# A change to a kernel

A Trainium2 kernel in Tile for eight cores. Each change is traced through the code before it is run; then its result is given, and at the end why.

## The inputs

From the reference program:

~~~python
D_MODEL = 1024
BATCH = 1
SEQ = 256
DEPTH = 2
N_HEADS = 16
HEAD_DIM = D_MODEL // N_HEADS
CONV_WIDTH = 31
D_FF = ((8 * D_MODEL // 3) + 127) // 128 * 128
N_EXPERTS = 8
TOP_K = 2
Q_BLOCK = 128
EPS = 1e-6
N_A_LAYERS = (DEPTH + 1) // 2
N_B_LAYERS = DEPTH - N_A_LAYERS
N_DENSE = (DEPTH + 1) // 2
N_MOE = DEPTH // 2
FORGET_BIAS_MEAN = 2.0
N_MIXERS = 2
N_POOL_LAYERS = (DEPTH + 1) // 2
N_ATTN_LAYERS = DEPTH // 2
POOL_WINDOWS = (2, 4, 8, 16)
N_POOL_GROUPS = len(POOL_WINDOWS)
POOL_GC = D_MODEL // N_POOL_GROUPS
HEAD_DIM_2 = 64
N_HEADS_2 = D_MODEL // HEAD_DIM_2
N_KV_HEADS = 4
N_GROUPS = N_HEADS_2 // N_KV_HEADS
WINDOW = 128
BLOCK = 128
QKV_DIM = (N_HEADS_2 + 2 * N_KV_HEADS) * HEAD_DIM_2
D_FF_2 = 2816
CONV_W = 3
RMS_EPS = 1e-6
_drawn_inputs = setup_float32
def setup_float32(seed=0):
    out = dict(first_inputs(seed))
    for name, value in second_inputs(seed + 1).items():
        if name != "x":
            out[name + "_2"] = value
    return out
def setup_float32(seed=0):
    import zlib
    import numpy as np
    out = dict(_drawn_inputs(seed))
    spreads = {}
    factors = {'pool_b_2': 2.817, 'attn_b_qkv_2': 4.136, 'ffn_conv_b_2': 3.291}
    for name, (base, spread) in spreads.items():
        noise = np.random.default_rng([zlib.crc32(name.encode()), seed]).standard_normal(out[name].shape)
        drawn = base * np.exp(spread * noise) if base else spread * noise
        out[name] = jnp.asarray(drawn.astype(out[name].dtype))
    for name, factor in factors.items():
        out[name] = (out[name] * factor).astype(out[name].dtype)
    return out
def setup_inputs():
    return {k: jnp.asarray(v).astype(jnp.bfloat16) for k, v in setup_float32(0).items()}
~~~

## The kernel

This version passes the check below. Parts that the changes do not touch are left out, as marked.

~~~python
import numpy as np
import ml_dtypes
import concourse.bass as bass
import concourse.tile as tile
from concourse import mybir
A = mybir.AluOpType
AF = mybir.ActivationFunctionType
ET = mybir.EngineType
BF = mybir.dt.bfloat16
F32 = mybir.dt.float32
I32 = mybir.dt.int32
ALL = ("core_a", "core_b", "hbm")
# ... lines 13 to 27 left out
def _consts():
# ... lines 29 to 33 left out
    ones = np.ones((128, 128))
    cb = np.concatenate([eye, mean, sel, tri, ones], 1).astype(ml_dtypes.bfloat16)
    iota = np.broadcast_to(np.arange(1, 257)[None, :], (128, 256))
# ... lines 37 to 41 left out
    cf = np.concatenate([iota, causal, mprev, caus, dprev, dcur], 1).astype(ml_dtypes.bfloat16)
    pc = np.zeros((8, 140), np.float32)
    for c in range(8):
        for w, win in enumerate((2, 4, 8, 16)):
            t = 32 * c + np.arange(32)
            pc[c, w * 32:(w + 1) * 32] = 1.0 / np.minimum(t + 1, win)
        for h in range(2):
            pc[c, 128 + h] = np.exp2(np.float32(-0.5 * (2 * c + h + 1)))
        pc[c, 130 + c] = 1.0
    return cb, cf, pc
def kernel(tc, ins, outs):
# ... lines 53 to 57 left out
    cf_d = nc.inline_tensor(cf_np, name="cft")
    pc_d = nc.inline_tensor(pc_np, name="pct")
    pid = nc.sync.partition_id()
    V, S, T = nc.vector, nc.scalar, nc.tensor
# ... lines 62 to 64 left out
    with (
        tc.sbuf_pool(name="wp", bufs=1) as wp,
        tc.sbuf_pool(name="cp", bufs=1) as cp,
# ... lines 68 to 71 left out
    ):
        def wt(shape, name):
            return wp.tile(shape, BF, name=name, tag="w", bufs=WB)
        def ps(shape, dt=F32, name="ps"):
            return pp.tile(shape, dt, name=name, tag="ps")
# ... lines 77 to 85 left out
        pend, W = [], {}
        def item(name, shape, *dmas):
            pend.append((name, shape, dmas))
        def pump(n, after=None):
            for _ in range(n):
                if not pend:
                    return
                name, shape, dmas = pend.pop(0)
                if shape is None:
                    for o, src in dmas:
                        nc.sync.dma_start(out=o, in_=src)
                    continue
                t = wt(shape, name)
                W[name] = t
                for f, src in dmas:
                    d = nc.sync.dma_start(out=f(t), in_=src)
                    if after is not None:
                        tc.add_manual_dep(d.ins, after.ins.name, SYNC, reason="load window")
                        after = None
        kp = lambda ap: ap.rearrange("(k p) n -> p k n", p=128)
        full = lambda t: t[:]
        cols = lambda a, b: (lambda t: t[:, :, a:b])
# ... lines 108 to 114 stand in the diff
        pc = cp.tile([128, 140], F32, name="pc")
        bfc = cp.tile([128, 2], BF, name="bfc")
        snk = cp.tile([128, 2], BF, name="snk")
        bv = cp.tile([1, 64], BF, name="bv")
        rw = cp.tile([128, 8, 8], BF, name="rw")
        rb = cp.tile([32, 8], BF, name="rb")
        xo = cp.tile([32, 1024], BF, name="xo")
        nc.scalar.dma_start(out=cb[:], in_=cb_d[:, :])
        nc.scalar.dma_start(out=vrA[0:16], in_=r8(ins["mix_norm"]))
        xt = wt([128, 2, 1024], "xt")
        xv = ins["x"][0].rearrange("(b p) d -> p b d", p=128)
        nc.sync.dma_start(out=xt[:, 0], in_=xv[:, 0])
        nc.sync.dma_start(out=xt[:, 1], in_=xv[:, 1])
        nc.sync.dma_start(out=vrA[16:47], in_=ins["conv_w_dw"][0, :, bass.ds(pid * 128, 128)])
        nc.sync.dma_start(out=vrA[47:48], in_=ins["conv_b_dw"][0:1, bass.ds(pid * 128, 128)])
        nc.sync.dma_start(out=vrA[48:50], in_=ins["conv_b_in"][0].rearrange("(h c) -> h c", h=2)[:, bass.ds(pid * 128, 128)])
        wv = kp(ins["conv_w_in"][0])
        item("win", [128, 8, 256], (cols(128, 256), wv[:, :, bass.ds(pid * 128 + 1024, 128)]),
             (cols(0, 128), wv[:, :, bass.ds(pid * 128, 128)]))
        pump(1)
        def small(*dmas):
# ... lines 136 to 156 stand in the diff
                     (lambda t: t[:, :, 1], usrc[:, k0:k0 + n]))
        def ffn_dn_items(name, src):
            item(name + "d0", [128, 2, 1024], (full, kp(src[0:256])))
            item(name + "d1", [96, 1024], (full, src[256:352]))
        def ffn_in(name):
            return [W[f"{name}{k // 3 * 3}"][:, k % 3] for k in range(8)]
# ... lines 163 to 190 stand in the diff
        item("pw", [128, 4, 2, 256], (full, ins["pool_w_2"][0].rearrange("g (k p) d -> p g k d", p=128)))
        def ffn2_items(l):
            w = kp(ins["ffn_w_in_2"][l])
            ffn_items(f"ffb{l}", w[:, :, bass.ds(pid * 352, 352)], w[:, :, bass.ds(pid * 352 + 2816, 352)])
            ffn_dn_items(f"ffb{l}", ins["ffn_w_out_2"][l])
        ffn2_items(0)
        qkv = kp(ins["attn_w_qkv_2"][0])
        item("w2", [128, 8, 256], (cols(0, 128), qkv[:, :, bass.ds(pid * 128, 128)]),
             (cols(128, 192), qkv[:, :, bass.ds(kvs * 64 + 1024, 64)]),
             (cols(192, 256), qkv[:, :, bass.ds(kvs * 64 + 1280, 64)]))
        wv2 = kp(ins["attn_w_o_2"][0])
        for i in range(4):
            item(f"wo2{i}", [128, 2, 1024], (full, wv2[:, 2 * i:2 * i + 2, :]))
        ffn2_items(1)
        def pump_to(last, after=None, n=99):
# ... lines 206 to 212 stand in the diff
        zt_ = cp.tile([128, 512], BF, name="zt")
        V.memset(zt_[:], 0.0)
        V.memset(eps[:], 1e-6)
        up = cp.tile([128, 286], BF, name="up")
        V.memset(up[:, 0:30], 0.0)
        wm = pwm.tile([128, 512], F32, name="wm")
        def warm(n):
            for _ in range(n):
# ... lines 221 to 223 left out
        def bc(col, n):
            return col.unsqueeze(2).to_broadcast([128, 8, n])
# ... lines 226 to 230 left out
        def allgather_feat(h):
            ag = sb.tile([128, 8, 256], BF, name="ag", tag="ag", bufs=1)
            exchange(ag[:].rearrange("p k (r t) -> p k r t", r=8), h[:], repeat="R p k t -> S p k R t")
            return ag
        def send_tok(ys):
            rs = {b: keep([128, 1024], BF, "rc", f"rc{b}") for b in ys}
            with tc.collective(replica_groups=G8, shared_outs=[r[:] for r in rs.values()], sems=len(ys)) as cc:
                inc = {}
                for b, sem in zip(ys, cc.sems):
                    inc[b] = (sem, cc.remote_dma_broadcast_einops(rs[b][:], ys[b][:], remote_sem=sem, sizes=dict(j=16),
                                                                  rearrange="R (S j) f -> S (R j) f"))
                for b in ys:
                    cc.wait_inc(*inc[b], acquire=[rs[b][:]])
            return rs
# ... lines 245 to 250 left out
        def reduce_recv(rs, order=None):
            nb = len(rs)
            q = ps([128, 8, 16 * nb])
            first = None
            for b in rs:
                for ft in range(8):
                    m = T.matmul(q[:, ft, b * 16:(b + 1) * 16], lhsT=rs[b][:, ft * 128:(ft + 1) * 128], rhs=sel16,
# ... lines 258 to 260 left out
        def rstd_of(x, n, nxt=None):
            sq = tmp([128, 8, n], BF, "sq")
            S.activation(sq[:], x, AF.Square)
            q = ps([128, n])
# ... lines 265 to 267 left out
            S.activation(sd[:], q[:], AF.Sqrt, bias=eps[:])
            if nxt is not None:
                nxt()
            rs = tmp([128, n], F32, "rs")
            V.reciprocal(rs[:], sd[:])
            return rs
        def bcr(rs, n):
# ... lines 275 to 281 stand in the diff
                V.tensor_tensor(out=xg[:], in0=x, in1=bc(g, n), op=A.mult)
# ... lines 283 to 289 stand in the diff
        vvA = cp.tile([128, 50], F32, name="vvA")
        st0 = cp.tile([128, 2], F32, name="st0")
        junk = keep([128, 1024], BF, "junk", "rc0")
        junk2 = keep([128, 1024], BF, "junk2", "rc1")
        p_ = ps([128, 50], BF)
        T.transpose(p_[:], vrA[:], ident[0:50, 0:50])
        S.activation(junk[:], xt[:, 0], AF.Square, accum_out=st0[:, 0:1])
        S.copy(vvA[:], p_[:])
        V.scalar_tensor_tensor(out=junk2[:], in0=xt[:, 1], scalar=1.0, in1=xt[:, 1], op0=A.mult, op1=A.mult,
                               accum_out=st0[:, 1:2])
        mixg = [vvA[:, 0:8], vvA[:, 8:16]]
        sd0 = cp.tile([128, 2], F32, name="sd0")
        S.activation(sd0[:], st0[:], AF.Sqrt, scale=1.0 / 1024, bias=eps[:])
        S.preload_act_table(AF.Sigmoid)
        rs0 = cp.tile([128, 2], F32, name="rs0")
        V.reciprocal(rs0[:], sd0[:])
        dia = cp.tile([128, 2, 128], BF, name="dia")
        for b in range(2):
            V.tensor_scalar(out=dia[:, b], in0=ident, scalar1=rs0[:, b:b + 1], scalar2=None, op0=A.mult)
        h0 = sb.tile([128, 8, 256], BF, name="h0", tag="ag", bufs=1)
        win = W["win"]
        pa, pg = ps([128, 256]), ps([128, 256])
# ... lines 312 to 314 left out
        for kt in range(8):
            q = ps([128, 256])
# ... lines 317 to 325 left out
        for kt in range(5, 8):
# ... lines 327 to 329 left out
        wdw = lambda k: vvA[:, 16 + k:17 + k]
        for k in range(9):
            nc.gpsimd.tensor_scalar(out=dg[k], in0=ident, scalar1=wdw(k), scalar2=None, op0=A.mult)
        for k in range(9, 14):
            S.activation(dg[k], ident, AF.Copy, scale=wdw(k))
        for k in range(14, 20):
            V.tensor_scalar(out=dg[k], in0=ident, scalar1=wdw(k), scalar2=None, op0=A.mult)
        sg = tmp([128, 256], F32, "sg", 3)
        S.activation(sg[:], pg[:], AF.Sigmoid, bias=vvA[:, 49:50])
        S.preload_act_table(AF.Sqrt)
        V.scalar_tensor_tensor(out=up[:, 30:286], in0=pa[:], scalar=vvA[:, 48:49], in1=sg[:], op0=A.add, op1=A.mult)
        for k in range(20, 31):
            V.tensor_scalar(out=dg[k], in0=ident, scalar1=wdw(k), scalar2=None, op0=A.mult)
        q = ps([128, 256])
        for k in range(31):
# ... lines 345 to 363 stand in the diff
        x0 = xres()
        V.tensor_tensor(out=x0[:], in0=q[:], in1=bc(bout, 32), op=A.add)
        warm(2)
# ... lines 367 to 373 stand in the diff
        V.tensor_tensor(out=cd[:], in0=cu[:], in1=bcr(mu, 32), op=A.subtract)
        cg = tmp([128, 8, 32], F32, "xg")
        V.tensor_tensor(out=cg[:], in0=cd[:], in1=bc(lng, 32), op=A.mult)
        rs = rstd_of(cd[:], 32, pre(AF.Silu))
        warm(4)
        V.tensor_tensor(out=cg[:], in0=cg[:], in1=bcr(rs, 32), op=A.mult)
        V.tensor_tensor(out=cg[:], in0=cg[:], in1=bc(lnb, 32), op=A.add)
        zt = tmp([128, 8, 32], BF, "hn")
        S.activation(zt[:], cg[:], AF.Silu)
        S.preload_act_table(AF.Sqrt)
        q = ps([128, 8, 32])
        for ft in range(8):
            for kt in range(8):
                T.matmul(q[:, ft], lhsT=W[f"wout{kt // 2}"][:, kt % 2, ft * 128:(ft + 1) * 128], rhs=zt[:, kt],
                         start=kt == 0, stop=kt == 7)
        x1 = xres()
        V.tensor_tensor(out=x1[:], in0=x0[:], in1=q[:], op=A.add)
        dbg("x1", x1)
        FT = ((0, 128), (128, 128), (256, 96))
        perm = lambda ap: ap.rearrange("p (b s j) -> p s b j", b=2, j=16)
        nat = lambda ap: ap.rearrange("p (s b j) -> p s b j", b=2, j=16)
        class Down:
            def __init__(self, dn):
                self.dn, self.q = dn, {}
            def add(self, act, i):
                m = FT[i][1]
                ys = {}
                for b in range(2):
                    for hf in range(2):
                        if i == 0:
                            self.q[b, hf] = ps([128, 512])
                        q = self.q[b, hf]
                        T.matmul(q[:], lhsT=act[0:m, i, b * 128:(b + 1) * 128],
                                 rhs=self.dn[i][0:m, hf * 512:(hf + 1) * 512], start=i == 0, stop=i == 2)
# ... lines 408 to 414 stand in the diff
            act = sb.tile([128, 3, 256], BF, name="act", tag="act", bufs=1)
            D = Down(dn)
# ... lines 417 to 425 stand in the diff
                S.activation(sg[0:m], g[0:m], AF.Silu)
                V.tensor_tensor(out=perm(act[0:m, i]), in0=nat(sg[0:m]), in1=nat(u[0:m]), op=A.mult)
            S.preload_act_table(AF.Sqrt)
# ... lines 429 to 434 stand in the diff
            act = sb.tile([128, 3, 256], BF, name="act", tag="act", bufs=1)
            D = Down(dn)
            fin = None
            def finish(i, m, sg, c):
                V.tensor_tensor(out=perm(act[0:m, i]), in0=nat(sg[0:m]), in1=nat(c[0:m]), op=A.mult)
            for i, (f0, m) in enumerate(FT):
                us, cs = {}, {}
# ... lines 442 to 450 stand in the diff
                                 bias=vv2[0:m, i, 12 + l * 2 + h:13 + l * 2 + h])
                    cs[h] = c
                for h, t in ((1, 1), (1, 0), (0, 1), (0, 0)) if i == 2 else ((1, 1), (0, 1), (1, 0), (0, 0)):
                    o = 2 - t
                    V.scalar_tensor_tensor(out=cs[h][0:m, o:256], in0=us[h][0:m, 0:256 - o],
                                           scalar=vv2[0:m, i, l * 6 + t * 2 + h:l * 6 + t * 2 + h + 1],
                                           in1=cs[h][0:m, o:256], op0=A.mult, op1=A.add)
                sg = tmp([128, 256], F32, "sgf", 3)
                S.activation(sg[0:m], cs[1][0:m], AF.Silu)
                if fin is not None:
                    finish(*fin)
                fin = (i, m, sg, cs[0])
            finish(*fin)
            S.preload_act_table(AF.Sqrt)
# ... lines 465 to 481 stand in the diff
        for kt in range(8):
# ... lines 483 to 492 stand in the diff
            for kt in range(8):
                T.matmul(q[:], lhsT=lhs(kt), rhs=ag[:, kt], start=kt == 0, stop=kt == 7)
            return q
        UN = ((0, 0), (0, 1), (1, 0), (1, 1))
        def attend(src, mins, v, sinks):
            mx, p, pn = {}, {}, {}
            for h, qb in UN:
                n = 128 * (qb + 1)
                m_ = tmp([128, 4], F32, "mx", 4)
                s_in = src(h, qb, m_[:, 0:1])
# ... lines 503 to 507 left out
            po = ps([128, 256])
            pTs, ptps = {}, {}
            def weigh(h):
                pT = tmp([128, 3, 128], BF, "pT", 2)
                ptp = ps([128, 3, 128], BF)
                for qb in range(2):
                    n = 128 * (qb + 1)
                    m_, pp_ = mx[h, qb], p[h, qb]
                    if sinks is not None:
                        V.tensor_tensor(out=m_[:, 2:3], in0=m_[:, 2:3], in1=m_[:, 3:4], op=A.add)
# ... lines 518 to 520 left out
                    for kb in range(qb + 1):
                        T.transpose(ptp[:, qb + kb], pn[:, kb * 128:(kb + 1) * 128], ident)
                pTs[h], ptps[h] = pT, ptp
            def mix(h):
                hs = slice(h * 64, h * 64 + 64)
                pT, ptp = pTs[h], ptps[h]
                V.tensor_copy(pT[:, 0:1], ptp[:, 0:1])
                S.copy(pT[:, 1:3], ptp[:, 1:3])
                T.matmul(po[hs, 0:128], lhsT=v(h, 0), rhs=pT[:, 0], start=True, stop=True)
                T.matmul(po[hs, 128:256], lhsT=v(h, 0), rhs=pT[:, 1], start=True, stop=False)
                T.matmul(po[hs, 128:256], lhsT=v(h, 1), rhs=pT[:, 2], start=False, stop=True)
            weigh(0)
            weigh(1)
# ... lines 534 to 559 stand in the diff
        S.activation(ls[:, 1], ls[:, 1], AF.Exp, scale=-1.0)
        S.activation(ls[:, 1], ls[:, 1], AF.Ln, bias=1.0)
        v1 = keep([128, 2, 128], BF, "v", "v")
        V.tensor_copy(v1[:, 0], qv[:, 0, 0:128])
        S.copy(v1[:, 1], qv[:, 1, 0:128])
        qT = keep([128, 256], BF, "qT", "qT")
        kT = keep([128, 256], BF, "kT", "kT")
        q = proj(lambda kt: wq[:, kt])
        S.mul(qT[:], q[:], -0.125)
        V.scalar_tensor_tensor(out=ls[:, 0], in0=ls[:, 0], scalar=0.0, in1=ls[:, 1], op0=A.min, op1=A.subtract)
        hl = tmp([128, 2, 2, 2], BF, "hl", 1)
        V.tensor_copy(hl[:, 0], ls[:, 0])
        V.tensor_tensor(out=hl[:, 1], in0=ls[:, 0], in1=hl[:, 0], op=A.subtract)
        q = proj(lambda kt: wkv[:, kt, 130:258])
        V.tensor_copy(kT[:], q[:])
        triw = cb[:, 272:528]
        sc = {}
        for h, qb in UN:
            n = 128 * (qb + 1)
            q = ps([128, n])
# ... lines 580 to 583 left out
                    T.matmul(q[:, 128:256], lhsT=hl[:, part, 1, h:h + 1].to_broadcast([128, 128]), rhs=triw[:, 0:128],
                             start=False, stop=False)
            T.matmul(q[:, n - 128:n], lhsT=ident, rhs=cf[:, 384:512], start=False, stop=False)
            sc[h, qb] = q
        for h, qb in UN:
            hs = slice(h * 64, h * 64 + 64)
            T.matmul(sc[h, qb][:], lhsT=qT[hs, qb * 128:(qb + 1) * 128], rhs=kT[hs, 0:128 * (qb + 1)], start=False,
                     stop=True)
        def src1(h, qb, m_):
            V.tensor_reduce(out=m_, in_=sc[h, qb][:], op=A.min, axis=mybir.AxisListType.X)
# ... lines 594 to 602 stand in the diff
        for kt in range(8):
            m = T.matmul(pl[:], lhsT=hf[:, kt], rhs=rwf[:, kt], start=kt == 0, stop=kt == 7)
        lg = tmp([32, 8], F32, "lg", 1)
        V.tensor_tensor(out=lg[:], in0=pl[:], in1=rb[:], op=A.add)
        m8 = tmp([32, 8], F32, "m8", 1)
        V.max(m8[:], lg[:])
        nm = tmp([32, 3], F32, "nm", 1)
        V.tensor_scalar(out=nm[:, 0:1], in0=m8[:, 0:1], scalar1=-1.0, scalar2=None, op0=A.mult)
        eg = tmp([32, 8], F32, "eg", 1)
        S.activation(eg[:], lg[:], AF.Exp, bias=nm[:, 0:1])
        S.preload_act_table(AF.Silu)
        hb = tmp([128, 8, 32], BF, "hn")
        V.tensor_copy(hb[:], hf[:])
        ptk = ps([32, 1024], BF)
        for kt in range(8):
            T.transpose(ptk[:, kt * 128:(kt + 1) * 128], hb[:, kt], ident)
        gt = tmp([32, 8], F32, "gt", 1)
        V.scalar_tensor_tensor(out=gt[:], in0=lg[:], scalar=m8[:, 1:2], in1=eg[:], op0=A.is_ge, op1=A.mult,
                               accum_out=nm[:, 1:2])
        V.reciprocal(nm[:, 2:3], nm[:, 1:2])
        V.tensor_scalar(out=gt[:], in0=gt[:], scalar1=nm[:, 2:3], scalar2=None, op0=A.mult)
        gall = sb.tile([128, 2, 8], F32, name="gall", tag="gall", bufs=1)
        exchange(gall[:], gt[:], sizes=dict(b=2, j=16), repeat="R (b j) f -> S (R j) b f")
        xh = tmp([128, 8, 16], BF, "xh", 1)
# ... lines 627 to 633 stand in the diff
            i0 = cc.remote_dma_broadcast_einops(hall[:], htk[:], remote_sem=cc.sems[0], sizes=dict(b=2, j=16),
                                                repeat="R (b j) f -> S (R j) b f")
            i1 = cc.remote_dma_broadcast_einops(xha[:], xh[:].rearrange("p k t -> p (k t)"), remote_sem=cc.sems[1],
                                                repeat="R p f -> S p R f")
            cc.wait_inc(cc.sems[0], i0, acquire=[hall[:]])
            cc.wait_inc(cc.sems[1], i1, acquire=[xha[:]])
        ge = tmp([128, 2], F32, "ge", 1)
        gm = tmp([128, 8], F32, "gm", 2)
        for b in range(2):
            V.tensor_tensor_reduce(out=gm[:], in0=gall[:, b], in1=pc[:, 130:138], scale=1.0, scalar=0.0, op0=A.mult,
                                   op1=A.add, accum_out=ge[:, b:b + 1])
# ... lines 645 to 652 stand in the diff
        warm(5)
        cnt = tmp([1, 1], I32, "cnt", 1)
        V.tensor_copy(cnt[:], pq[0:1, 2:3])
        pos = tmp([128, 2], F32, "pos", 1)
        V.tensor_tensor(out=pos[:], in0=pq[:, 0:2], in1=mk[:], op=A.mult)
        def select(base):
            sel = keep([128, 2, NS], BF, "sel", "sel", 2)
            sgw = keep([128, 2, NS], BF, "sgw", "sgw", 2)
            for b in range(2):
                V.tensor_scalar(out=sel[:, b], in0=cf[:, base:base + NS], scalar1=pos[:, b:b + 1], scalar2=None,
                                op0=A.is_equal)
            for b in range(2):
                V.tensor_scalar(out=sgw[:, b], in0=cf[:, base:base + NS], scalar1=pos[:, b:b + 1],
                                scalar2=ge[:, b:b + 1], op0=A.is_equal, op1=A.mult)
            return sel, sgw
        def gather(sel):
            hx = keep([128, 8, NS], BF, "hx", "ag")
            for half in range(2):
                q = ps([128, 4, NS])
                for i in range(4):
                    ft = half * 4 + i
                    for b in range(2):
                        T.matmul(q[:, i], lhsT=hall[:, b, ft * 128:(ft + 1) * 128], rhs=sel[:, b], start=b == 0, stop=b == 1)
                if half == 0:
                    V.tensor_copy(hx[:, 0:4], q[:])
                else:
                    S.copy(hx[:, 4:8], q[:])
            return hx
        def spread(sgw, st):
            q = ps([NS, 2, 128], BF)
            for b in range(2):
                T.transpose(q[:, b], sgw[:, b], ident)
# ... lines 685 to 687 left out
        def expert(hx, yx, gu, dn):
            axs = [keep([128, 11, NS], BF, "ax0", "ax", 2), keep([128, 11, NS], BF, "ax1", "ax", 2)]
            ax = [axs[i // 11][:, i % 11] for i in range(22)]
            for ft in range(22):
                g, u = ps([128, NS]), ps([128, NS])
                o = (ft % 2) * 128
                if ft % 2 == 0:
                    wgc, wuc = gu(ft // 2)
# ... lines 696 to 700 left out
                S.activation(sg[:], g[:], AF.Silu)
                V.tensor_tensor(out=ax[ft], in0=sg[:], in1=u[:], op=A.mult)
                between(ft)
            yq = [ps([NS, 512]), ps([NS, 512])]
            for ft in range(22):
                if ft % 2 == 0:
                    wdc = dn(ft // 2)
                for hf_ in range(2):
                    T.matmul(yq[hf_][:], lhsT=ax[ft], rhs=wdc[:, ft % 2, hf_ * 512:(hf_ + 1) * 512],
                             start=ft == 0, stop=ft == 21)
            pre_ = []
            for b, hf_ in SO[:4]:
                q = ps([128, 512])
# ... lines 714 to 716 left out
            S.copy(yx[:, 512:1024], yq[1][:])
# ... lines 718 to 725 left out
        with tc.If(nreg > NS):
# ... lines 727 to 730 left out
            with tc.For_i(0, 22) as i_:
                tg = ov([128, 2, 8, 128], "og")
                td = keep([128, 1024], BF, "od", "ys0")
                nc.sync.dma_start(out=tg[:, 0], in_=gsrc[:, :, bass.ds(i_ * 128, 128)])
                nc.sync.dma_start(out=tg[:, 1], in_=usrc[:, :, bass.ds(i_ * 128, 128)])
                nc.sync.dma_start(out=td[:], in_=ins["moe_w_down"][0, 0][bass.ds(i_ * 128, 128), :])
                g, u = ps([128, NS]), ps([128, NS])
# ... lines 738 to 742 left out
                S.activation(sg[:], g[:], AF.Silu)
                a_ = tmp([128, NS], BF, "axo", 2)
                V.tensor_tensor(out=a_[:], in0=sg[:], in1=u[:], op=A.mult)
                for hf_ in range(2):
                    q = ps([NS, 512])
                    T.matmul(q[:], lhsT=a_[:], rhs=td[:, hf_ * 512:(hf_ + 1) * 512], start=True, stop=True)
                    sl = slice(hf_ * 512, (hf_ + 1) * 512)
                    V.tensor_tensor(out=yacc[:, sl], in0=yacc[:, sl], in1=q[:], op=A.add)
# ... lines 751 to 753 left out
        def gu_m(c):
            if c:
                pump_to("ffb0d1", None, 2)
            return W.pop(f"mg{c}"), W.pop(f"mu{c}")
        def dn_m(c):
            if c:
                pump_to("ffb0d1", None, 1)
            return W.pop(f"md{c}")
        st = keep([NS, 3, 128], BF, "st", "st")
        yx = keep([NS, 1024], BF, "yx", "hall")
        gm_ = cp.tile([128, 8], F32, name="gm_")
        pbs = cp.tile([128, 8], F32, name="pbs")
        f2 = cp.tile([128, 8], F32, name="f2")
        g2m = cp.tile([128, 8, 128], BF, name="g2m")
        eps2 = cp.tile([128, 1], F32, name="eps2")
        hsel = tmp([128, 128], F32, "hsel", 1)
# ... lines 770 to 775 stand in the diff
                V.tensor_tensor(out=f2[:], in0=fing, in1=fing, op=A.mult)
                V.memset(eps2[:], 1e-12)
                V.memset(hsel[:], 0.0)
            elif 3 <= ft < 11:
                V.tensor_scalar(out=g2m[:, ft - 3], in0=onesM, scalar1=f2[:, ft - 3:ft - 2], scalar2=None, op0=A.mult)
            elif 11 <= ft < 18:
                r = ft - 11
                V.scalar_tensor_tensor(out=hsel[:], in0=xha[:, r], scalar=pc[:, 131 + r:132 + r], in1=hsel[:],
                                       op0=A.mult, op1=A.add)
# ... lines 785 to 787 left out
        for b in (2, 0, 1):
            y = ytile(b)
            for hf_ in range(2):
                sl = slice(hf_ * 512, (hf_ + 1) * 512)
                if pre_:
                    q = pre_.pop(0)
                else:
                    q = ps([128, 512])
# ... lines 796 to 799 left out
                else:
                    S.copy(y[:, sl], q[:])
# ... lines 802 to 804 left out
        xe = cp.tile([128, 8, 48], F32, name="xe")
        V.tensor_tensor(out=xe[:, :, 0:16], in0=hsel[:].rearrange("p (k t) -> p k t", t=16), in1=q[:, :, 32:48], op=A.add)
        V.tensor_tensor(out=xe[:, :, 16:48], in0=x3[:], in1=q[:, :, 0:32], op=A.add)
# ... lines 808 to 811 left out
        V.tensor_tensor(out=hh[:], in0=xe[:], in1=bc(gm_[:], 48), op=A.mult)
        xb = tmp([128, 8, 32], F32, "xb", 1)
        V.tensor_tensor(out=xb[:], in0=xe[:, :, 16:48], in1=bc(fing, 32), op=A.mult)
        q = ps([128, 96])
        for kt in range(8):
            T.matmul(q[:, 0:48], lhsT=onesM, rhs=sq2[:, kt], start=kt == 0, stop=kt == 7)
        for kt in range(8):
# ... lines 819 to 822 left out
        V.scalar_tensor_tensor(out=m2[:], in0=m1[:], scalar=1e-6, in1=q[:, 48:96], op0=A.mult, op1=A.add)
# ... lines 824 to 829 left out
        V.tensor_tensor(out=hh[:], in0=hh[:], in1=bcr(rr, 48), op=A.mult)
        r1_ = tmp([128, 32], F32, "r1", 1)
        V.reciprocal(r1_[:], sd1[:])
        nc.gpsimd.tensor_tensor(out=xb[:], in0=xb[:], in1=bcr(r1_, 32), op=A.mult)
        nc.gpsimd.tensor_tensor(out=xb[:], in0=xb[:], in1=bc(pbs[:], 32), op=A.add)
        s_ = tmp([128, 8, 48], F32, "s_")
        V.tensor_tensor(out=s_[:, :, 1:48], in0=hh[:, :, 1:48], in1=hh[:, :, 0:47], op=A.add)
        s4 = tmp([128, 6, 48], F32, "s4", 1)
        V.tensor_tensor(out=s4[:, :, 3:48], in0=s_[:, 2:8, 3:48], in1=s_[:, 2:8, 1:46], op=A.add)
        s8 = tmp([128, 4, 48], F32, "s8", 1)
        V.tensor_tensor(out=s8[:, :, 7:48], in0=s4[:, 2:6, 7:48], in1=s4[:, 2:6, 3:44], op=A.add)
        s16 = tmp([128, 2, 48], F32, "s16", 1)
        V.tensor_tensor(out=s16[:, :, 16:48], in0=s8[:, 2:4, 16:48], in1=s8[:, 2:4, 8:40], op=A.add)
        pm = tmp([128, 8, 32], F32, "pm", 1)
        for g, src in enumerate((s_[:, 0:2, 16:48], s4[:, 0:2, 16:48], s8[:, 0:2, 16:48], s16[:, :, 16:48])):
            V.tensor_tensor(out=pm[:, 2 * g:2 * g + 2], in0=src,
                            in1=pc[:, g * 32:(g + 1) * 32].unsqueeze(1).to_broadcast([128, 2, 32]), op=A.mult)
        pb = tmp([128, 8, 32], BF, "pb", 1)
        V.tensor_tensor(out=pb[:], in0=pm[:], in1=hh[:, :, 16:48], op=A.subtract)
        q = ps([128, 8, 32])
        pw = W["pw"]
        for g in range(4):
            for dt in range(2):
                for kt in range(2):
                    T.matmul(q[:, 2 * g + dt], lhsT=pw[:, g, kt, dt * 128:(dt + 1) * 128], rhs=pb[:, 2 * g + kt],
                             start=kt == 0, stop=kt == 1)
        yy = tmp([128, 8, 32], F32, "yy", 1)
        V.tensor_tensor(out=yy[:], in0=q[:], in1=bc(plsc, 32), op=A.mult)
# ... lines 858 to 864 stand in the diff
        V.tensor_scalar(out=sk[:], in0=snk[:], scalar1=-1.0, scalar2=None, op0=A.mult)
        bms2 = []
        for h in range(2):
            bm = tmp([128, 384], F32, "bm", 2)
            V.scalar_tensor_tensor(out=bm[:, 128:384], in0=cf[:, 768:1024], scalar=pc[:, 128 + h:129 + h],
# ... lines 870 to 876 stand in the diff
        ag = allgather_feat(norm(x5[:], 32, nmix[1], nxt=pre(AF.Exp)))
        warm(9)
        qT = keep([128, 256], BF, "qT", "qT")
        kT = keep([128, 256], BF, "kT", "kT")
        w2 = W["w2"]
        q = proj(lambda kt: w2[:, kt, 0:128])
        S.activation(qT[:], q[:], AF.Identity, scale=-0.125, bias=b8[:])
        q = ps([128, 256])
# ... lines 885 to 892 stand in the diff
            sc2[h, qb] = ps([128, 128 * (qb + 1)])
            T.matmul(sc2[h, qb][:], lhsT=qT[hs, qb * 128:(qb + 1) * 128], rhs=kT[hs, 0:128 * (qb + 1)], start=True,
                     stop=True)
        v2 = keep([128, 2, 64], BF, "v", "v")
        for tb in range(2):
            q = ps([128, 64])
            for kt in range(8):
                T.matmul(q[:], lhsT=ag[:, kt, tb * 128:(tb + 1) * 128], rhs=w2[:, kt, 192:256], start=kt == 0, stop=False)
            T.matmul(q[:], lhsT=ones[0:1, :], rhs=bv[:], start=False, stop=True)
            S.copy(v2[:, tb], q[:])
        def src2(h, qb, m_):
            n = 128 * (qb + 1)
            t = tmp([128, 256], F32, "s", 2)
            V.tensor_tensor_reduce(out=t[:, 0:n], in0=sc2[h, qb][:], in1=bms2[h][qb], scale=1.0, scalar=sk[:, h:h + 1],
# ... lines 907 to 913 stand in the diff
        rs_ = ffn_conv(ag, ffn_in("ffb1"), ffn_dn("ffb1"), 1)
        q, m = reduce_recv(rs_)
        x7 = add_res(x6, q)
        dbg("x7", x7)
        hb = norm(x7[:], 32, nfg)
        warm(2)
        ptk = ps([32, 1024], BF)
        for kt in range(8):
            T.transpose(ptk[:, kt * 128:(kt + 1) * 128], hb[:, kt], ident)
        htk = keep([32, 1024], BF, "htk", "ys0")
        V.tensor_copy(htk[:, 0:512], ptk[:, 0:512])
        S.copy(htk[:, 512:1024], ptk[:, 512:1024])
        fall = sb.tile([128, 2, 1024], BF, name="fall", tag="hall", bufs=1)
        exchange(fall[:], htk[:], sizes=dict(b=2, j=16), repeat="R (b j) f -> S (R j) b f")
# ... lines 928 to 930 left out
~~~

## The check

Each version is built for the chip and then run in the instruction-level simulator with its race detector on. The run must end, and the outputs must be finite and agree with the reference within bounds. A version can fail by a data race, a semaphore race, a deadlock, NaN or inf, wrong values, a read of memory that it has not written, or a refusal by the build. The simulator fills memory that was never written with NaN and refuses most reads of bytes that still belong to an earlier tile. Tile gives a tile its slot at its first write; tiles of one tag take their slots in the order in which the code first writes them, while other ready work may be reordered; a deadlock over slots is found when the kernel is built.

## Change 1, to the kernel above

~~~diff
--- before.py
+++ after.py
@@ -108,7 +108,8 @@
         r8 = lambda ap: ap.rearrange("l (k p) -> (l k) p", p=128)
         r1 = lambda ap: ap.rearrange("(k p) -> k p", p=128)
         vrA = cp.tile([50, 128], BF, name="vrA")
-        vr = cp.tile([114, 128], BF, name="vr")
+        vr = cp.tile([48, 128], BF, name="vr")
+        vrC = cp.tile([74, 128], BF, name="vrC")
         vc = cp.tile([16, 352], BF, name="vc")
         cb = cp.tile([128, 528], BF, name="cb")
         cf = cp.tile([128, 1024], BF, name="cf")
@@ -136,21 +137,33 @@
             pend.append((None, None, dmas))
         kvs = pid // 2
         wv = kp(ins["conv_w_out"][0])
+        abq = ins["attn_b_qkv_2"]
+        queue = [(xo[:], ins["x"][0, bass.ds(pid * 32, 32), :]), (vr[16:24], r8(ins["conv_ln_g"])),
+                 (vr[24:32], r8(ins["conv_ln_b"])), (vr[32:40], r8(ins["conv_b_out"])), (vr[0:16], r8(ins["ffn_norm"])),
+                 (vr[40:48], r1(ins["kv_norm"])),
+                 (bfc[:], ins["b_f"][bass.ds(pid * 2, 2)].unsqueeze(0).broadcast_to([128, 2])),
+                 (cf[:, 256:512], cf_d[:, 256:512]),
+                 (rw[:], ins["router_w"][0].rearrange("(k p) e -> p k e", p=128)),
+                 (rb[:], ins["router_b"][0:1, :].broadcast_to([32, 8])),
+                 (pc[:], pc_d[bass.ds(pid, 1), :].broadcast_to([128, 140])),
+                 (cf[:, 0:256], cf_d[:, 0:256]),
+                 (vrC[0:8], r1(ins["final_norm"])), (vrC[8:16], ins["pool_b_2"][0].rearrange("g (k p) -> (g k) p", p=128)),
+                 (vrC[16:24], r8(ins["pool_scale_2"])), (vrC[24:40], r8(ins["norm_mix_2"])),
+                 (vrC[40:56], r8(ins["norm_ffn_2"])), (vrC[56:64], r1(ins["norm_f_2"])),
+                 (vrC[64:65], abq[0:1, bass.ds(pid * 128, 128)]),
+                 (vrC[65:66, 0:64], abq[0:1, bass.ds(kvs * 64 + 1024, 64)]),
+                 (vrC[65:66, 64:128], abq[0:1, bass.ds(kvs * 64 + 1024, 64)]),
+                 (vc[0:12], ins["ffn_conv_w_2"].rearrange("l t (h c) -> (l t h) c", h=2)[:, bass.ds(pid * 352, 352)]),
+                 (vc[12:16], ins["ffn_conv_b_2"].rearrange("l (h c) -> (l h) c", h=2)[:, bass.ds(pid * 352, 352)]),
+                 (cf[:, 512:1024], cf_d[:, 512:1024]),
+                 (snk[:], ins["attn_sinks_2"][0:1, bass.ds(pid * 2, 2)].broadcast_to([128, 2])),
+                 (bv[:], abq[0:1, bass.ds(kvs * 64 + 1280, 64)])]
+        def some(n):
+            for _ in range(min(n, len(queue))):
+                small(queue.pop(0))
         for i in range(4):
             item(f"wout{i}", [128, 2, 1024], (full, wv[:, 2 * i:2 * i + 2, :]))
-            if i == 0:
-                small((xo[:], ins["x"][0, bass.ds(pid * 32, 32), :]), (vr[0:16], r8(ins["ffn_norm"])),
-                      (vr[16:24], r8(ins["conv_ln_g"])), (vr[24:32], r8(ins["conv_ln_b"])),
-                      (vr[32:40], r8(ins["conv_b_out"])))
-            if i == 1:
-                small((vr[40:48], r1(ins["kv_norm"])), (vr[48:56], r1(ins["final_norm"])),
-                      (vr[56:64], ins["pool_b_2"][0].rearrange("g (k p) -> (g k) p", p=128)),
-                      (vr[64:72], r8(ins["pool_scale_2"])), (vr[72:88], r8(ins["norm_mix_2"])))
-            if i == 2:
-                small((vr[88:104], r8(ins["norm_ffn_2"])), (vr[104:112], r1(ins["norm_f_2"])),
-                      (vr[112:113], ins["attn_b_qkv_2"][0:1, bass.ds(pid * 128, 128)]),
-                      (vr[113:114, 0:64], ins["attn_b_qkv_2"][0:1, bass.ds(kvs * 64 + 1024, 64)]),
-                      (vr[113:114, 64:128], ins["attn_b_qkv_2"][0:1, bass.ds(kvs * 64 + 1024, 64)]))
+            some(2 if i < 3 else 0)
         def ffn_items(name, gsrc, usrc):
             for (k0, n) in ((0, 3), (3, 3), (6, 2)):
                 item(f"{name}{k0}", [128, n, 2, 352], (lambda t: t[:, :, 0], gsrc[:, k0:k0 + n]),
@@ -163,28 +176,22 @@
         def ffn_dn(name):
             return [W[name + "d0"][:, 0], W[name + "d0"][:, 1], W[name + "d1"][:]]
         ffn_items("ffa", kp(ins["ffn_w_gate"][0]), kp(ins["ffn_w_up"][0]))
-        small((vc[0:12], ins["ffn_conv_w_2"].rearrange("l t (h c) -> (l t h) c", h=2)[:, bass.ds(pid * 352, 352)]),
-              (vc[12:16], ins["ffn_conv_b_2"].rearrange("l (h c) -> (l h) c", h=2)[:, bass.ds(pid * 352, 352)]),
-              (pc[:], pc_d[bass.ds(pid, 1), :].broadcast_to([128, 140])),
-              (bfc[:], ins["b_f"][bass.ds(pid * 2, 2)].unsqueeze(0).broadcast_to([128, 2])))
-        small((snk[:], ins["attn_sinks_2"][0:1, bass.ds(pid * 2, 2)].broadcast_to([128, 2])),
-              (bv[:], ins["attn_b_qkv_2"][0:1, bass.ds(kvs * 64 + 1280, 64)]),
-              (rw[:], ins["router_w"][0].rearrange("(k p) e -> p k e", p=128)),
-              (rb[:], ins["router_b"][0:1, :].broadcast_to([32, 8])))
         ffn_dn_items("ffa", ins["ffn_w_down"][0])
         kvf = kp(ins["w_kvf"])
         item("wkv", [128, 8, 258], (cols(0, 128), kvf[:, :, bass.ds(pid * 128 + 1024, 128)]),
              (cols(128, 130), kvf[:, :, bass.ds(pid * 2 + 2048, 2)]),
              (cols(130, 258), kvf[:, :, bass.ds(pid * 128, 128)]))
         item("wq", [128, 8, 128], (full, kp(ins["w_q"][0])[:, :, bass.ds(pid * 128, 128)]))
-        small((cf[:], cf_d[:, :]))
+        some(2)
         wv1 = kp(ins["w_o"][0])
         for i in range(4):
             item(f"wo{i}", [128, 2, 1024], (full, wv1[:, 2 * i:2 * i + 2, :]))
+            some(1)
         gsrc, usrc = kp(ins["moe_w_gate"][0, 0]), kp(ins["moe_w_up"][0, 0])
         for c in range(11):
             item(f"mg{c}", [128, 8, 256], (full, gsrc[:, :, c * 256:(c + 1) * 256]))
             item(f"mu{c}", [128, 8, 256], (full, usrc[:, :, c * 256:(c + 1) * 256]))
+            some(2)
         dsrc = kp(ins["moe_w_down"][0, 0])
         for c in range(11):
             item(f"md{c}", [128, 2, 1024], (full, dsrc[:, 2 * c:2 * c + 2, :]))
@@ -206,7 +213,7 @@
             while n and pend and any(p[0] == last for p in pend):
                 pump(1, after)
                 n -= 1
-        pump(12)
+        pump_to("ffa6")
         ident, onesM, sel16 = cb[:, 0:128], cb[:, 128:256], cb[:, 256:272]
         tri, ones = cb[:, 272:400], cb[:, 400:528]
         eps = cp.tile([128, 1], F32, name="eps")
@@ -275,7 +282,7 @@
             return rs[:].unsqueeze(1).to_broadcast([128, 8, n])
         def pre(f):
             return lambda: S.preload_act_table(f)
-        def norm(x, n, g, dt=BF, nxt=None):
+        def norm(x, n, g, dt=BF, nxt=None, load=None):
             src = x
             if g is not None:
                 xg = tmp([128, 8, n], F32, "xg")
@@ -283,7 +290,9 @@
                 src = xg[:]
             rs = rstd_of(x, n, nxt)
             h = tmp([128, 8, n], dt, "hn")
-            V.tensor_tensor(out=h[:], in0=src, in1=bcr(rs, n), op=A.mult)
+            m = V.tensor_tensor(out=h[:], in0=src, in1=bcr(rs, n), op=A.mult)
+            if load:
+                pump_to(load, m)
             return h
         def xres():
             return sb.tile([128, 8, 32], F32, name="xr", tag="xr", bufs=2)
@@ -345,19 +354,21 @@
             T.matmul(q[:], lhsT=dg[k], rhs=up[:, k:k + 256], start=k == 0, stop=k == 30)
         ct = tmp([128, 256], BF, "ct")
         S.activation(ct[:, 0:128], q[:, 0:128], AF.Identity, bias=vvA[:, 47:48])
-        V.tensor_scalar(out=ct[:, 128:256], in0=q[:, 128:256], scalar1=vvA[:, 47:48], scalar2=None, op0=A.add)
+        m = V.tensor_scalar(out=ct[:, 128:256], in0=q[:, 128:256], scalar1=vvA[:, 47:48], scalar2=None, op0=A.add)
         cu = a2a_feat(ct)
-        vv = cp.tile([128, 114], F32, name="vv")
+        pump_to("wo1", m)
+        vv = cp.tile([128, 48], F32, name="vv")
+        vvC = cp.tile([128, 66], F32, name="vvC")
         vv2 = cp.tile([128, 3, 16], F32, name="vv2")
-        p_ = ps([128, 114], BF)
-        T.transpose(p_[:], vr[:], ident[0:114, 0:114])
+        p_ = ps([128, 48], BF)
+        T.transpose(p_[:], vr[:], ident[0:48, 0:48])
         V.tensor_copy(vv[:], p_[:])
         ffng = [vv[:, 0:8], vv[:, 8:16]]
         lng, lnb, bout, kvg = vv[:, 16:24], vv[:, 24:32], vv[:, 32:40], vv[:, 40:48]
-        fing, plb, plsc = vv[:, 48:56], vv[:, 56:64], vv[:, 64:72]
-        nmix = [vv[:, 72:80], vv[:, 80:88]]
-        nffn = [vv[:, 88:96], vv[:, 96:104]]
-        nfg = vv[:, 104:112]
+        fing, plb, plsc = vvC[:, 0:8], vvC[:, 8:16], vvC[:, 16:24]
+        nmix = [vvC[:, 24:32], vvC[:, 32:40]]
+        nffn = [vvC[:, 40:48], vvC[:, 48:56]]
+        nfg = vvC[:, 56:64]
         q = ps([128, 8, 32], BF)
         for kt in range(8):
             T.transpose(q[:, kt], xo[:, kt * 128:(kt + 1) * 128], ident[0:32, 0:32])
@@ -367,7 +378,6 @@
         q = ps([128, 32])
         for kt in range(8):
             m = T.matmul(q[:], lhsT=onesM, rhs=cu[:, kt], start=kt == 0, stop=kt == 7)
-        pump_to("wkv", m)
         cd = tmp([128, 8, 32], F32, "cd", 1)
         mu = tmp([128, 32], F32, "mu")
         V.tensor_copy(mu[:], q[:])
@@ -408,7 +418,7 @@
                     if i == 2:
                         y = ytile(b)
                         V.tensor_copy(y[:, 0:512], self.q[b, 0][:])
-                        S.copy(y[:, 512:1024], self.q[b, 1][:])
+                        self.last = S.copy(y[:, 512:1024], self.q[b, 1][:])
                         ys[b] = y
                 return ys
         def ffn_dense(ag, w_in, dn):
@@ -417,9 +427,7 @@
             for i, (f0, m) in enumerate(FT):
                 g, u = ps([128, 256]), ps([128, 256])
                 for kt in range(8):
-                    mm = T.matmul(g[0:m], lhsT=w_in[kt][:, 0, f0:f0 + m], rhs=ag[:, kt], start=kt == 0, stop=kt == 7)
-                    if i == 0 and kt == 0:
-                        pump_to("mg0", mm)
+                    T.matmul(g[0:m], lhsT=w_in[kt][:, 0, f0:f0 + m], rhs=ag[:, kt], start=kt == 0, stop=kt == 7)
                 for kt in range(8):
                     T.matmul(u[0:m], lhsT=w_in[kt][:, 1, f0:f0 + m], rhs=ag[:, kt], start=kt == 0, stop=kt == 7)
                 sg = tmp([128, 256], F32, "sg", 3)
@@ -429,6 +437,7 @@
             for i in range(3):
                 ys = D.add(act, i)
             rs = send_tok(ys)
+            pump_to("mu2", D.last)
             warm(6)
             return rs
         def ffn_conv(ag, w_in, dn, l):
@@ -442,9 +451,7 @@
                 for h in (1, 0):
                     u = ps([128, 256])
                     for kt in range(8):
-                        mm = T.matmul(u[0:m], lhsT=w_in[kt][:, h, f0:f0 + m], rhs=ag[:, kt], start=kt == 0, stop=kt == 7)
-                        if i == 0 and h == 1 and kt == 0:
-                            pump_to("ffb10", mm)
+                        T.matmul(u[0:m], lhsT=w_in[kt][:, h, f0:f0 + m], rhs=ag[:, kt], start=kt == 0, stop=kt == 7)
                     us[h] = u
                     c = tmp([128, 256], F32, "cc", 4)
                     S.activation(c[0:m], u[0:m], AF.Identity, scale=vv2[0:m, i, l * 6 + 4 + h:l * 6 + 5 + h],
@@ -465,17 +472,15 @@
             for i in range(3):
                 ys = D.add(act, i)
             rs = send_tok(ys)
+            if l == 0:
+                pump_to("ffb10", D.last)
             warm(6)
             return rs
         def add_res(x, q):
             xn_ = xres()
             V.tensor_tensor(out=xn_[:], in0=x[:], in1=q[:], op=A.add)
             return xn_
-        ag = allgather_feat(norm(x1[:], 32, ffng[0], nxt=pre(AF.Silu)))
-        for i, (f0, m) in enumerate(FT):
-            p_ = ps([128, 16], BF)
-            T.transpose(p_[0:m], vc[:, f0:f0 + m], ident[0:16, 0:16])
-            V.tensor_copy(vv2[0:m, i], p_[0:m])
+        ag = allgather_feat(norm(x1[:], 32, ffng[0], nxt=pre(AF.Silu), load="mu1"))
         warm(8)
         rs_ = ffn_dense(ag, ffn_in("ffa"), ffn_dn("ffa"))
         wkv, wq = W["wkv"], W["wq"]
@@ -483,10 +488,9 @@
             V.tensor_scalar(out=wkv[:, kt], in0=wkv[:, kt], scalar1=kvg[:, kt:kt + 1], scalar2=None, op0=A.mult)
             V.tensor_scalar(out=wq[:, kt], in0=wq[:, kt], scalar1=mixg[1][:, kt:kt + 1], scalar2=None, op0=A.mult)
         q, m = reduce_recv(rs_)
-        pump_to("mu0", m)
         x2 = add_res(x1, q)
         dbg("x2", x2)
-        ag = allgather_feat(norm(x2[:], 32, None, nxt=lambda: S.preload_act_table_set("natural_log_exp_and_others")))
+        ag = allgather_feat(norm(x2[:], 32, None, nxt=lambda: S.preload_act_table_set("natural_log_exp_and_others"), load="mu5"))
         warm(9)
         def proj(lhs):
             q = ps([128, 256])
@@ -534,26 +538,25 @@
             mix(0)
             mix(1)
             return po
-        def out_proj(po, x, name):
+        def out_proj(po, x, name, load):
             S.preload_act_table(AF.Sqrt)
             oT = tmp([128, 256], BF, "oT", 1)
             V.tensor_copy(oT[:, 0:128], po[:, 0:128])
-            S.copy(oT[:, 128:256], po[:, 128:256])
+            m = S.copy(oT[:, 128:256], po[:, 128:256])
             ot = a2a_feat(oT)
+            pump_to(load, m)
             warm(4)
             q = ps([128, 8, 32])
             for ft in range(8):
                 for kt in range(8):
-                    m = T.matmul(q[:, ft], lhsT=W[f"{name}{kt // 2}"][:, kt % 2, ft * 128:(ft + 1) * 128], rhs=ot[:, kt],
-                                 start=kt == 0, stop=kt == 7)
-            return add_res(x, q), m
+                    T.matmul(q[:, ft], lhsT=W[f"{name}{kt // 2}"][:, kt % 2, ft * 128:(ft + 1) * 128], rhs=ot[:, kt],
+                             start=kt == 0, stop=kt == 7)
+            return add_res(x, q)
         qv = ps([128, 2, 130])
         for tb in range(2):
             for kt in range(8):
-                m = T.matmul(qv[:, tb], lhsT=ag[:, kt, tb * 128:(tb + 1) * 128], rhs=wkv[:, kt, 0:130], start=kt == 0,
-                             stop=kt == 7)
-                if tb == 0 and kt == 0:
-                    pump_to("mg4", m)
+                T.matmul(qv[:, tb], lhsT=ag[:, kt, tb * 128:(tb + 1) * 128], rhs=wkv[:, kt, 0:130], start=kt == 0,
+                         stop=kt == 7)
         ls = tmp([128, 4, 2, 2], F32, "ls", 1)
         V.tensor_tensor(out=ls[:, 0], in0=qv[:, :, 128:130], in1=bfc[:].unsqueeze(1).to_broadcast([128, 2, 2]), op=A.add)
         V.scalar_tensor_tensor(out=ls[:, 1], in0=ls[:, 0], scalar=-1.0, in1=ls[:, 0], op0=A.mult, op1=A.max)
@@ -594,9 +597,8 @@
             return sc[h, qb][:]
         po = attend(src1, None, lambda h, tb: v1[:, tb, h * 64:h * 64 + 64], None)
         rwf = cp.tile([128, 8, 8], F32, name="rwf")
-        x3, m = out_proj(po, x2, "wo")
+        x3 = out_proj(po, x2, "wo", "mu7")
         V.tensor_copy(rwf[:], rw[:])
-        pump_to("mu4", m)
         dbg("x3", x3)
         hf = norm(x3[:], 32, ffng[1], F32, nxt=pre(AF.Exp))
         pl = ps([32, 8])
@@ -627,7 +629,8 @@
         V.tensor_copy(xh[:], x3[:, :, 16:32])
         htk = keep([32, 1024], BF, "htk", "ys0")
         V.tensor_copy(htk[:, 0:512], ptk[:, 0:512])
-        S.copy(htk[:, 512:1024], ptk[:, 512:1024])
+        m = S.copy(htk[:, 512:1024], ptk[:, 512:1024])
+        pump_to("md4", m)
         hall = sb.tile([128, 2, 1024], BF, name="hall", tag="hall", bufs=1)
         xha = keep([128, 8, 128], BF, "xha", "xha")
         with tc.collective(replica_groups=G8, shared_outs=[hall[:], xha[:]], sems=2) as cc:
@@ -645,8 +648,7 @@
         mk = tmp([128, 2], BF, "mk", 1)
         V.tensor_scalar(out=mk[:], in0=ge[:], scalar1=0.0, scalar2=None, op0=A.is_gt)
         pq = ps([128, 4])
-        m = T.matmul(pq[:, 2:3], lhsT=ones, rhs=mk[:, 0:1], start=True, stop=False)
-        pump_to("md1", m)
+        T.matmul(pq[:, 2:3], lhsT=ones, rhs=mk[:, 0:1], start=True, stop=False)
         T.matmul(pq[:, 2:3], lhsT=ones, rhs=mk[:, 1:2], start=False, stop=True)
         T.matmul(pq[:, 0:2], lhsT=tri, rhs=mk[:], start=True, stop=False)
         T.matmul(pq[:, 1:2], lhsT=ones, rhs=mk[:, 0:1], start=False, stop=True)
@@ -770,6 +772,14 @@
         def between(ft):
             if ft == 0:
                 spread(sgw, st)
+            elif ft == 1:
+                p_ = ps([128, 66], BF)
+                T.transpose(p_[:], vrC[0:66], ident[0:66, 0:66])
+                V.tensor_copy(vvC[:], p_[:])
+                for i, (f0, m) in enumerate(FT):
+                    p_ = ps([128, 16], BF)
+                    T.transpose(p_[0:m], vc[:, f0:f0 + m], ident[0:16, 0:16])
+                    V.tensor_copy(vv2[0:m, i], p_[0:m])
             elif ft == 2:
                 V.tensor_tensor(out=gm_[:], in0=fing, in1=nmix[0], op=A.mult)
                 V.tensor_tensor(out=pbs[:], in0=plb, in1=plsc, op=A.mult)
@@ -858,7 +868,7 @@
         x4 = xres()
         V.tensor_tensor(out=x4[:], in0=xb[:], in1=yy[:], op=A.add)
         dbg("x4", x4)
-        ag = allgather_feat(norm(x4[:], 32, nffn[0], nxt=pre(AF.Silu)))
+        ag = allgather_feat(norm(x4[:], 32, nffn[0], nxt=pre(AF.Silu), load="wo23"))
         warm(9)
         rs_ = ffn_conv(ag, ffn_in("ffb0"), ffn_dn("ffb0"), 0)
         sk = cp.tile([128, 2], F32, name="sk")
@@ -870,7 +880,7 @@
                                    in1=cf[:, 512:768], op0=A.mult, op1=A.add)
             bms2.append((bm[:, 256:384], bm[:, 128:384]))
         b8 = tmp([128, 1], F32, "b8", 1)
-        V.tensor_scalar(out=b8[:], in0=vv[:, 112:113], scalar1=-0.125, scalar2=None, op0=A.mult)
+        V.tensor_scalar(out=b8[:], in0=vvC[:, 64:65], scalar1=-0.125, scalar2=None, op0=A.mult)
         q, m = reduce_recv(rs_)
         x5 = add_res(x4, q)
         dbg("x5", x5)
@@ -885,8 +895,7 @@
         for hs in (slice(0, 64), slice(64, 128)):
             for kt in range(8):
                 m = T.matmul(q[hs], lhsT=w2[:, kt, 128:192], rhs=ag[:, kt], start=kt == 0, stop=kt == 7)
-        pump_to("ffb1d1", m)
-        V.tensor_scalar(out=kT[:], in0=q[:], scalar1=vv[:, 113:114], scalar2=None, op0=A.add)
+        V.tensor_scalar(out=kT[:], in0=q[:], scalar1=vvC[:, 65:66], scalar2=None, op0=A.add)
         sc2 = {}
         for h, qb in UN:
             hs = slice(h * 64, h * 64 + 64)
@@ -907,7 +916,7 @@
                                    op0=A.add, op1=A.min, accum_out=m_)
             return t[:, 0:n]
         po = attend(src2, None, lambda h, tb: v2[:, tb], sk)
-        x6, m = out_proj(po, x5, "wo2")
+        x6 = out_proj(po, x5, "wo2", "ffb1d1")
         dbg("x6", x6)
         ag = allgather_feat(norm(x6[:], 32, nffn[1], nxt=pre(AF.Silu)))
         warm(9)
~~~

### Trace

1. Hunks in order.
- `vr` becomes [48,128]; `vrC` [74,128] is added in `cp`.
- The small loads move to `queue` (26 entries), appended one per `small` by `some(n)`. `cf` is loaded in three column pieces.
- The `small` blocks behind `ffn_items("ffa")` and behind `wq` go; `some(2)`, `some(1)` and `some(2)` calls stand behind `wq`, each `wo{i}` and each `mu{c}`.
- `pump(12)` becomes `pump_to("ffa6")`.
- `norm` gets `load`, pumping behind its last multiply.
- The conv output pumps to `wo1`; `vv` is split into `vv` [128,48] and `vvC` [128,66]; views are renumbered; `pump_to("wkv")` goes.
- `Down.last` is added; the pumps in `ffn_dense` and `ffn_conv` move behind `send_tok`.
- The `vc` transposes leave the first FFN; `mu1`, `mu2`, `mu5`, `mu7`, `md4` and `wo23` are new pump targets, and the `ffb1d1` pump moves into the second `out_proj`.
- `out_proj` takes `load` and returns one value.
- `between(1)` fills `vvC` and `vv2` through PSUM tag `ps`.
- Bias reads move to `vvC[:, 64:65]` and `vvC[:, 65:66]`.

2. Is each queue entry in the form `pump` unpacks? `small(queue.pop(0))` stores `dmas = ((o, src),)`, and `for o, src in dmas` unpacks one pair. Yes.

3. Do all 26 entries reach `pend`? The `wout` loop gives 2+2+2+0 = 6 (`xo`, ln_g, ln_b, b_out, ffn_norm, kv_norm). Behind `wq`: 8 (`bfc`, `cf[:, 256:512]`). The `wo` loop: 12 (`rw`, `rb`, `pc`, `cf[:, 0:256]`). The `mg`/`mu` loop adds two per trip: c=0 final_norm and pool_b; c=1 pool_scale and norm_mix; c=2 norm_ffn and norm_f; c=3 row 64 and the first half of row 65; c=4 the other half and `vc[0:12]`; c=5 `vc[12:16]` and `cf[:, 512:1024]`; c=6 `snk` and `bv`. That makes 26. From c=7 on, `min(n, len(queue))` is 0.

4. Which rows are written? `vr`: 0:16, 16:24, 24:32, 32:40, 40:48, all 48. `vrC`: 0:8, 8:16, 16:24, 24:40, 40:56, 56:64, 64, and 65 in two halves, so 0 to 65. Rows 66 to 73 are never written; are they read? The only read is `vrC[0:66]`, so no.

5. Are the columns renumbered correctly? Old `vv` 48 maps to `vvC` 0. `fing` 0:8, `plb` 8:16, `plsc` 16:24, `nmix` 24:40, `nffn` 40:56, `nfg` 56:64, q bias 64, k bias 65. Each matches its `vrC` row.

6. Is every small load traced before its first read? A stop at a named item leaves the smalls behind that item pending.
- `pump_to("ffa6")` issues wout0, `xo`, ln_g, wout1, ln_b, b_out, wout2, ffn_norm, kv_norm, wout3, ffa0, ffa3, ffa6. The `vr` transpose and the `xo` transposes come later.
- `pump_to("wo1", m)` issues ffad0, ffad1, wkv, wq, `bfc`, `cf[:, 256:512]`, wo0, `rw`, wo1. `bfc` is read at `ls`, and `cf[:, 384:512]` in the first scores, both later.
- `load="mu1"` issues `rb`, wo2, `pc`, wo3, `cf[:, 0:256]`, mg0, mu0, final_norm, pool_b, mg1, mu1.
- `pump_to("mu2", D.last)` issues pool_scale, norm_mix, mg2, mu2.
- `load="mu5"` issues norm_ffn, norm_f, mg3, mu3, row 64, half of 65, mg4, mu4, the other half, `vc[0:12]`, mg5, mu5.
- `out_proj(po, x2, "wo", "mu7")` issues `vc[12:16]`, `cf[:, 512:1024]`, mg6, mu6, `snk`, `bv`, mg7, mu7.
Router reads of `rw`, `rb` and `pc[:, 130:138]` follow. The reads of `vrC` and `vc` are in `between(1)`, later than all of these. `snk`, `bv` and `cf[:, 512:1024]` are read in the last layer.

7. Are weights in `W` at each lookup? `ffn_dn("ffa")` needs ffad0 and ffad1: issued to `wo1`. `W["wkv"]`, `W["wq"]`: likewise. `wo0` to `wo3` by `mu1`. `pump_to("md4", m)` brings mg8 to mu10 and md0 to md4. `gu_m(0)` pops mg0 and mu0 without a pump. For c=1, md5 and md6 are issued; c=2 md7, md8; c=3 md9, md10; c=4 pw, ffb00; c=5 ffb03, ffb06; c=6 ffb0d0, ffb0d1; afterwards `any(...)` is false. All `md` precede `dn_m`. No small is left in `pend` to use up a count of 2. `load="wo23"` issues w2 and wo20 to wo23; `pump_to("ffb10", D.last)` issues ffb10; `out_proj(..., "wo2", "ffb1d1")` issues the last four before `ffn_in("ffb1")`.

8. Can the `w` slots deadlock? At `md4` up to 22+5 = 27 tiles can be live, where the earlier `md1` point had 24. `WB` is not printed. The order of first writes among `w` items is unchanged, so the question is whether a release can need a later load. If md2 must wait for mg0, mg0 is released by the matmuls of ft 0 and 1, which need mg0, mu0 and `hx`, none of them a later weight. The collective tiles `hall` and `xha` use other tags. Through the tiles that these matmuls read, a wait there closes no circle; the order of the engines' queues is not traced here.

9. Can the new `after` edges close a circle? Each `m` is traced before the pumped DMA: the `ct` bias add, the last multiply of `norm`, the `oT` copy, the `htk` copy, `D.last`. Each depends only on earlier loads. `self.last` is set for b=0 and b=1 at i=2, and `send_tok` comes after the third `D.add`, so it exists in both callers. For l=1 the pump is skipped and nothing is needed from it.

10. Does removing the early pumps remove any needed wait? The manual dependency only bounds the load window; the printed matmuls still read the `W` tiles themselves, so Tile derives the data semaphores.

11. `between(1)`: T writes `p_` [128,66] bf16, 132 B, within one bank; V copies it to fp32 `vvC`. Operands start at partition 0, `ident[0:66, 0:66]` matches. The Trainium skill's PSUM page says a 2-byte transpose writes pairs of slots as a word and pads an odd count; 66, 48 and 16 are even. Then for the `FT` pieces 128, 128, 96 a [m,16] result goes to `vv2[0:m, i]`. The `vv2` rows 96 to 127 of i=2 are unwritten, but `ffn_conv` reads `[0:m]` with m=96. Each `p_` is released by its V copy, while `g` and `u` of ft 1 were already consumed by the silu and multiply. No circle over `ps`.

12. First readers of `vvC`: is any read earlier than ft=1? `fing`, `nmix[0]`, `plb` and `plsc` are read at ft=2, `f2` at 3 to 10, `nffn[0]` and the biases later. The router uses `ffng[1]`, which stays in `vv`. First reader of `vv2` is `ffn_conv`. `m` and `p_` are local in `between`.

13. Callers of the changed signature: `x3 = out_proj(...)` and `x6 = out_proj(...)` both take one value. No printed line uses the lost `m`. The `cp` growth is about 256 B, for `vrC`; `vv` plus `vvC` hold the same 114 columns.

14. Nothing found fails. The riskiest new access is the late read of `vrC[0:66]` and `vc` at ft=1, covered by `out_proj(po, x2, "wo", "mu7")`, which drains `vc[12:16]`, the last of their loads. The remaining uncertainty is the unprinted `WB` with the deeper `md4` prefetch. The forecast is a pass.

Verdict before the run: it passes the check (chance of passing: 87 in 100).

### Result

The version passed the check.

## Why change 1 passed

A near version produced NaN or inf:

~~~text
concourse.bass_interp.WorkerFailure: Worker process crashed during simulation: 1 (exit code 1), 2 (exit code 1), 3 (exit code 1), 4 (exit code 1), 5 (exit code 1), 6 (exit code 1), 7 (exit code 1), 8 (exit code 1)
Worker 1 raised bass_rust.NonfiniteError: ps_785 has 512 nan elements, 25%
(The other workers' errors are in this exception's `raised`, and on stderr.)
~~~

From that version to this one:

~~~diff
--- before.py
+++ after.py
@@ -596,11 +596,4 @@
             V.tensor_reduce(out=m_, in_=sc[h, qb][:], op=A.min, axis=mybir.AxisListType.X)
             return sc[h, qb][:]
-        p_ = ps([128, 66], BF)
-        T.transpose(p_[:], vrC[0:66], ident[0:66, 0:66])
-        V.tensor_copy(vvC[:], p_[:])
-        for i, (f0, m) in enumerate(FT):
-            p_ = ps([128, 16], BF)
-            T.transpose(p_[0:m], vc[:, f0:f0 + m], ident[0:16, 0:16])
-            V.tensor_copy(vv2[0:m, i], p_[0:m])
         po = attend(src1, None, lambda h, tb: v1[:, tb, h * 64:h * 64 + 64], None)
         rwf = cp.tile([128, 8, 8], F32, name="rwf")
@@ -780,4 +773,12 @@
             if ft == 0:
                 spread(sgw, st)
+            elif ft == 1:
+                p_ = ps([128, 66], BF)
+                T.transpose(p_[:], vrC[0:66], ident[0:66, 0:66])
+                V.tensor_copy(vvC[:], p_[:])
+                for i, (f0, m) in enumerate(FT):
+                    p_ = ps([128, 16], BF)
+                    T.transpose(p_[0:m], vc[:, f0:f0 + m], ident[0:16, 0:16])
+                    V.tensor_copy(vv2[0:m, i], p_[0:m])
             elif ft == 2:
                 V.tensor_tensor(out=gm_[:], in0=fing, in1=nmix[0], op=A.mult)
~~~

The riskiest place is where `vc` is read. `pump` writes a small item only when it is taken from `pend`, and a read traced before that write has nothing to wait for: this rule comes from the code and from how dependencies are tracked.

`(vc[12:16], ...)` is queue entry 23, appended behind `mu5`. `load="mu5"` stops once `mu5` is popped, so `vc[0:12]` (entry 22) is issued and `vc[12:16]` is not. It is issued by `pump_to(load, m)` in `out_proj(po, x2, "wo", "mu7")`.

The near version put the transposes before `po = attend(src1, ...)`, between those two pumps. All 66 read rows of `vrC` were already loaded, but rows 12 to 15 of `vc` were never written. A transpose of `vc[:, f0:f0 + m]` puts 16 columns into `p_`. Four bad rows give 4 columns of NaN on 128 partitions, 512 of 2048 elements, 25%: exactly the count for `ps_785`. The size points to a 128-row piece, likely the first.

In this version the same lines stand under `elif ft == 1`, after the `mu7` pump, so Tile orders each transpose behind the loads. The first readers, `fing` at ft == 2 and `vv2` in `ffn_conv`, come later still.

On a chip. No chip run of this version is shown, and a pass in the simulator leaves that open.

The trace in hindsight. Step 6 decided it: the list of items per pump puts `vc[12:16]` in the `mu7` batch, and step 14 names that load as the one to watch. Recounted, the 26 entries, the 48 and 66 rows, the 27 tiles at `md4` against 24 at `md1`, and the 132 B all hold. Step 8 rested on the unprinted `WB`, and step 10 partly on the builder. The pass settles the slot question for the build and the lack of a circle through the `after` edges.

To carry over. When small loads are spread through a prefetch list that is issued up to a named item, list what each pump has issued and check that every row that a read covers is loaded, in traced order, before that read; a load queued just behind the stopping item is still pending.
